# A change to a kernel

A Trainium2 kernel in Tile. Each change is traced through the code before it is run; then its result is given, and at the end why.

## The inputs

From the reference program:

~~~python
D_MODEL = 1024
BATCH = 1
SEQ = 1024
DEPTH = 2
N_MIXERS = 2
N_A = (DEPTH + 1) // 2
N_B = DEPTH // 2
N_META = 16
EXPAND = 2
E_CONV = EXPAND * D_MODEL
CONV_WIDTH = 3
E_MLSTM = EXPAND * D_MODEL
N_HEADS = 4
DV = E_MLSTM // N_HEADS
DK = DV // 2
QK = N_HEADS * DK
CHUNK = 64
RMS_EPS = 1e-6
kernel_name = "hybrid_shortconv_mlstm_interleaved"
_drawn_inputs = setup_inputs
def setup_inputs(seed: int = 0) -> dict:
    key = jax.random.key(seed)
    ks = jax.random.split(key, 12)
    f32 = jnp.float32
    x = jax.random.normal(ks[0], (BATCH, SEQ, D_MODEL), f32)
    meta_tokens = jax.random.normal(ks[1], (N_META, D_MODEL), f32)
    norm_w = 1.0 + 0.05 * jax.random.normal(ks[2], (DEPTH, D_MODEL), f32)
    conv_in_w = jax.random.normal(ks[3], (N_A, D_MODEL, 4 * E_CONV), f32) * D_MODEL ** -0.5
    conv_w = jax.random.normal(ks[4], (N_A, CONV_WIDTH, E_CONV), f32) * CONV_WIDTH ** -0.5
    conv_out_w = jax.random.normal(ks[5], (N_A, E_CONV, D_MODEL), f32) * E_CONV ** -0.5
    n_in = 2 * QK + 3 * E_MLSTM + 2 * N_HEADS
    mlstm_in_w = jax.random.normal(ks[6], (N_B, D_MODEL, n_in), f32) * D_MODEL ** -0.5
    i_bias = 0.1 * jax.random.normal(ks[7], (N_B, N_HEADS), f32)
    f_bias = jnp.linspace(3.0, 6.0, N_HEADS, dtype=f32)[None, :] + 0.1 * jax.random.normal(ks[8], (N_B, N_HEADS), f32)
    mlstm_gate_b = jnp.concatenate([i_bias, f_bias], axis=-1)
    mlstm_head_norm_w = 1.0 + 0.05 * jax.random.normal(ks[9], (N_B, E_MLSTM), f32)
    mlstm_out_w = jax.random.normal(ks[10], (N_B, E_MLSTM, D_MODEL), f32) * E_MLSTM ** -0.5
    final_norm_w = 1.0 + 0.05 * jax.random.normal(ks[11], (D_MODEL,), f32)
    return {"x": x, "meta_tokens": meta_tokens, "norm_w": norm_w, "conv_in_w": conv_in_w,
            "conv_w": conv_w, "conv_out_w": conv_out_w, "mlstm_in_w": mlstm_in_w,
            "mlstm_gate_b": mlstm_gate_b, "mlstm_head_norm_w": mlstm_head_norm_w,
            "mlstm_out_w": mlstm_out_w, "final_norm_w": final_norm_w}
def setup_inputs(seed=0):
    import zlib
    import numpy as np
    out = dict(_drawn_inputs(seed))
    spreads = {}
    factors = {'mlstm_head_norm_w': 4.128}
    for name, (base, spread) in spreads.items():
        noise = np.random.default_rng([zlib.crc32(name.encode()), seed]).standard_normal(out[name].shape)
        drawn = base * np.exp(spread * noise) if base else spread * noise
        out[name] = __import__('jax').numpy.asarray(drawn.astype(out[name].dtype))
    for name, factor in factors.items():
        out[name] = (out[name] * factor).astype(out[name].dtype)
    return out
~~~

## The kernel

This version passes the check below. Parts that the changes do not touch are left out, as marked.

~~~python
from contextlib import ExitStack
from copy import copy
from functools import partial
import concourse.bass as bass
import concourse.tile as tile
from concourse import bass_isa, mybir
from concourse._compat import with_exitstack
F32 = mybir.dt.float32
F16 = mybir.dt.float16
I32 = mybir.dt.int32
AF = mybir.ActivationFunctionType
ALU = mybir.AluOpType
# ... lines 13 to 17 left out
KT = D // P
# ... lines 19 to 21 left out
TH = TOK // 2
# ... lines 23 to 29 left out
HALF = 512
# ... lines 31 to 37 left out
OPS = ("P1", "P2", "P6", "P5", "P7", "P3", "P4")
# ... lines 39 to 42 left out
def trunk(ctx, tc, hx, wci, wco, wqk, wv, woz, wg, wmo, cw, nw, gb, hnw, fnw, out):
    nc = tc.nc
    const = ctx.enter_context(tc.tile_pool(name="const", bufs=1))
    small = ctx.enter_context(tc.tile_pool(name="small", bufs=4))
    wraw = ctx.enter_context(tc.tile_pool(name="wraw", bufs=3))
    wsum = ctx.enter_context(tc.tile_pool(name="wsum", bufs=2))
# ... lines 49 to 75 left out
    def split(dst, raw, s, eng=None, only=("hi", "lo")):
        hi, lo = dst
# ... lines 78 to 87 left out
    class Unit:
        def __init__(self, src, name, a21=False, layer=None, plain=False):
            self.src, self.name, self.a21, self.layer, self.plain, self.left = src, name, a21, layer, plain, 5
            self.ops, self.r, self.mx, self.rooms, self.sums, self.raws = {}, None, None, {}, [], None
        def put(self, raw, names, tag, only=("hi", "lo")):
# ... lines 93 to 97 left out
            for i, x in enumerate(names):
                self.ops[x] = pair(t, slice(None), i)
        def load(self, which=(0, 1)):
            self.r = self.r or [None, None]
            for i in which:
                r = self.raws[i] if self.raws else wraw.tile([P, 2, 512], F32, tag="raw", name=f"r{i}_{self.name}")
                nc.sync.dma_start(r, self.src[:, 2 * i : 2 * i + 2])
                self.r[i] = r
        def largest(self, which=(0, 1)):
# ... lines 107 to 115 left out
        def scales(self):
# ... lines 117 to 122 left out
                self.sums.append(wsum.tile([P, 2, 512], F32, tag="sum", name=f"s{i}_{self.name}"))
# ... lines 124 to 127 left out
        def operands(self, step, *only):
            only = only or ("hi", "lo")
            if step == "a":
                self.put(self.r[0], ("P1", "P2"), step, only)
            elif step == "b":
                self.put(self.sums[0], ("P6", "P5"), step, only)
            elif step == "c":
                self.put(self.sums[1], ("P7", "P3"), step, only)
            elif self.a21:
                self.put(self.r[1], ("A21", "P4"), step, only)
            else:
                self.put(self.r[1][:, 1:2, :], ("P4",), step, only)
        def stages(self):
            if self.plain:
                for stage in (self.load, self.largest, self.scales):
                    stage()
                    yield
                self.put(self.r[0], ("P1", "P2"), "a")
                yield
                self.put(self.r[1], ("A21", "P4"), "d")
                yield
                return
            if self.r is None:
                self.load()
            if self.mx is None:
                self.largest()
            self.scales()
# ... lines 155 to 157 left out
            for step in "abcd":
                self.operands(step)
# ... lines 160 to 164 left out
            raw = wraw.tile([P, 2, 512], F32, tag="raw", name=f"raw_{self.name}")[:, 0, :]
# ... lines 166 to 197 left out
    class Operands:
        def __init__(self, groups, spare=None, s=None, t1=0):
            self.first = t1
# ... lines 201 to 205 left out
        def hi(self, x, i, gs=None):
            for g in gs or range(len(self.q)):
                o, q = self.dst[g][x][0], self.q[g][i]
                if self.s is None:
                    nc.scalar.copy(o, q)
                else:
                    nc.scalar.activation(o, q, AF.Identity, scale=self.s)
        def lo(self, x, i, gs=None, eng=None):
# ... lines 214 to 227 left out
        def t1(self, eng=None, gs=None):
            self.sub(self.first, 1, 0, eng, gs)
        def t2(self, eng=None):
            self.sub(4, 3, self.first, eng)
        def t3(self, eng=None):
            self.sub(1, 3, 1, eng)
        def t4(self, eng=None):
            self.sub(2, 2, 4, eng)
    def moving_ops(groups, s, eng=None):
        u = Operands(groups, None, s)
        u.put("P1", 0)
        u.put("P2", 2)
        u.t1()
        u.put("P3", 3)
        u.t3(eng)
        u.t2()
        u.put("P6", 4)
        u.put("P5", 0)
        u.put("P7", 1)
        u.t4(eng)
        u.put("P4", 2)
# ... lines 249 to 322 left out
        def __init__(self, tmp, acc, n, blocks, name, sums=None):
# ... lines 324 to 356 left out
    class Normed:
# ... lines 358 to 368 left out
        def gain(self, x, gs=(0, 1)):
            for q, hv, w in self.tiles(x, gs):
                nc.scalar.activation(q, hv, AF.Identity, scale=w)
        def scale(self, x, rs, gs=(0, 1), eng=None):
# ... lines 373 to 377 left out
    class Squares:
# ... lines 379 to 383 left out
        def square(self):
# ... lines 385 to 413 left out
    with ExitStack() as l0:
# ... lines 415 to 422 left out
            return psum.tile([P, 2, 512], F32, tag="acc", name=name)
# ... lines 424 to 429 left out
        uo0 = [[tuple(p.tile([P, 2, TH], F16, name=f"u0_{r}_{x}_{i}") for x in ("hi", "lo")) for i in range(len(OPS))] for r, p in enumerate((kept_pool, ub_b))]
# ... lines 431 to 441 left out
        with ExitStack() as n0:
            nt = pool(n0, "nt0")
            b12 = tuple(nt.tile([P, 4, TH], F16, name=f"b12_{x}") for x in ("hi", "lo"))
            u32 = Normed(nt, 0, cols, "a")
            u = Operands(
                [
                    (q, {"B12": pair(b12, slice(None), slice(2 * r, 2 * r + 2)), **dict(zip(OPS, uo0[r]))})
                    for r, q in enumerate(u32.quarters)
                ],
                u32.spare,
            )
            rstds = [Rstd(nt, flat(acc_tile(f"psn{nh}")), TH // 5, 5, f"a{nh}") for nh in range(2)]
            held = [u32.quarters[kt % 2][kt // 4 * 2 + 1][:, kt // 2 % 2] for kt in range(KT)]
# ... lines 455 to 459 left out
            def total(nh, kts):
                for kt in kts:
                    rstds[nh].add(held[kt], range(5), kt == KT - 1)
            def product(name, *terms):
                acc = acc_tile(f"{name}_xc0")
                for n, (a, b) in enumerate(terms):
                    feed(
                        spans(acc), lambda kt: pair(unit.ops[a], slice(None), slice(kt * P, (kt + 1) * P)),
# ... lines 468 to 470 left out
            with by_hand(mybir.EngineType.PE):
# ... lines 472 to 481 left out
                rstds[0].root()
# ... lines 483 to 485 left out
                rs0 = rstds[0].back()
                u32.scale(0, rs0, (0,))
# ... lines 488 to 492 left out
                u32.gain(2, (1,))
                squares(1, (6, 7))
                u32.scale(0, rs0, (1,))
                plus(6, 7)
                u32.scale(2, rs0, (1,), nc.gpsimd)
                total(1, (5, 7))
                step()
                u.hi("P1", 0)
                rstds[1].root()
                u.lo("P1", 0)
                u.hi("P2", 2, (1,))
                rs1 = rstds[1].back()
            with by_hand():
                u.lo("P2", 2, (1,), nc.gpsimd)
                u32.scale(2, rs0, (0,))
                u.hi("P2", 2, (0,))
                u.lo("P2", 2, (0,))
# ... lines 510 to 512 left out
                c11 = product("c11", ("P1", "P1"), ("P2", "P2"))
                c21 = product("c21", ("A21", "P1"), ("P4", "P2"))
                u32.gain(3)
                u32.scale(3, rs1, eng=nc.gpsimd)
                u32.scale(1, rs1)
                u.hi("B12", 1)
                u.lo("B12", 1)
                u.hi("P3", 3)
                u.lo("P3", 3)
                c22 = product("c22", ("A21", "B12"), ("P4", "P3"))
                c12 = product("c12", ("P1", "B12"), ("P2", "P3"))
# ... lines 524 to 530 left out
                u.hi("P6", 4)
                u.lo("P6", 4)
                step()
                u.hi("P5", 0)
                u.lo("P5", 0)
# ... lines 536 to 538 left out
                u.t4(nc.gpsimd)
                u.hi("P7", 1)
                u.lo("P7", 1)
                step()
                step()
                u.hi("P4", 2)
                u.lo("P4", 2)
        tmp = pool(t0, "tmp0")
        gt = tuple(tmp.tile([P, 7, 2, TH], F16, name=f"g_{x}") for x in ("hi", "lo"))
        def project(name, on11, on12, on21, on22):
            unit = take(name)
            ops = unit.ops
# ... lines 551 to 553 left out
            def run(x, acc, fresh):
                i = OPS.index(x)
                feed(spans(acc), lambda kt: pair(ops[x], slice(None), slice(kt * P, (kt + 1) * P)), lambda kt, c: pair(uo0[kt // 2][i], slice(None), kt % 2, c), 4, fresh)
            x = acc_tile(f"x_{name}")
            w = acc_tile(f"w_{name}")
            run("P1", x, True)
            p1 = copy_out(x, ds, "p1", name)
            run("P2", w, True)
            on11(w, ds, p1)
            step()
            run("P6", x, False)
            u2 = copy_out(x, ds, "u2", name)
            run("P5", w, True)
            p5 = copy_out(w, ds, "p5", name)
            step()
            run("P7", x, False)
# ... lines 570 to 572 left out
            run("P3", w, False)
            on12(w, ds, u2)
            step()
            run("P4", x, False)
# ... lines 577 to 579 left out
        def conv_tile(j, g, between):
# ... lines 581 to 594 left out
            if j == NJ - 1:
                for un in range(2):
                    units[f"co3_{un}"].largest()
# ... lines 598 to 617 left out
        class Lane:
            def __init__(self, ops, new, pieces, quarter):
                self.ops, self.new, self.pieces, self.quarter = ops, new, pieces, quarter
        def add_product(name, groups, inv_g, copies, hook=None, direct_in=None, order=None):
            by_products = isinstance(inv_g, dict)
            taken = {}
            for un, gi in order or [(un, gi) for un in range(2) for gi in range(len(groups))]:
                lanes = groups[gi]
                if un not in taken:
                    unit = units.pop(f"{name}_{un}") if by_products else take(f"{name}_{un}")
                    taken[un] = unit.ops, None if by_products else times(unit.inv, inv_g, f"ds_{name}_{un}")
# ... lines 629 to 631 left out
                ops, ds = taken[un]
                if by_products:
                    ds = inv_g[un, gi]
                def run(op, lanes, accs, fresh):
                    for lane, acc in zip(lanes, accs):
                        for pieces in lane.pieces(acc):
                            for n in range(6):
                                (q, kt), passes = ((n // 2, n % 2), ((0, 0), (1, 0), (0, 1))) if by_products else ((n % 3, n // 3), PASSES)
                                a, b = passes[q]
                                for o, m, cols, opens in pieces:
                                    mm(
                                        o, ops[op][a][:, kt * 256 + m * P : kt * 256 + (m + 1) * P], lane.ops[op][b][:, kt, cols],
                                        fresh and opens and n == 0, n == 5,
                                    )
                                    fill()
# ... lines 647 to 659 left out
                def done(i, *quarters):
                    if hook:
                        hook(un, gi, i, [(nh, lane.quarter(un, mh, nh)) for mh, nh in quarters for lane in lanes])
                    elif i in ("P2", "P5", "P3"):
                        step()
                x, w = tiles("x"), tiles("w")
                run("P1", lanes, x, True)
                via_copy(lanes, x, 0, 0, "p1")
                done("P1")
                run("P2", lanes, w, True)
                direct(lanes, w, 0, 0)
                done("P2", (0, 0))
                run("P6", lanes, x, False)
                via_copy(lanes, x, 0, 1, "u2")
                done("P6")
                if len(lanes) == 1 and not order:
                    w = tiles("v")
                run("P5", lanes, w, True)
                direct(lanes, w, 1, 1)
                done("P5")
                run("P7", lanes, x, False)
                via_copy(lanes, x, 1, 1, "u3")
                done("P7", (1, 1))
                run("P3", lanes, w, False)
                direct(lanes, w, 0, 1)
                done("P3", (0, 1))
                run("P4", lanes, x, False)
                direct(lanes, x, 1, 0)
                done("P4", (1, 0))
        def whole_lane(ops, m):
            return Lane(
                ops, lambda name: used(acc_tile(name)),
# ... lines 692 to 694 left out
        def part_lane(ops, split):
            n = split[0].stop - split[0].start
            return Lane(
                ops, lambda name: acc_tile(name)[:, :, :n],
# ... lines 699 to 711 left out
        def group_ops(G, g32, mxg):
            s, inv = block_scale(mxg, WT, f"g{G}")
            if G == 3:
                flat = g32.rearrange("p e a n -> p e (a n)")
                for cs, ops in zip(SPLIT0, part_ops):
                    moving_ops([([flat[:, 2 * kh : 2 * kh + 2, c] for kh in range(2) for c in cs], ops)], s, nc.gpsimd)
# ... lines 718 to 725 left out
        for j in range(NJ):
# ... lines 727 to 730 left out
            if j == NJ - 1:
                early = pool(ahead, "ahead", side="right")
                for un in range(2):
                    unit = units[f"co3_{un}"]
                    unit.raws = [early.tile([P, 2, 512], F32, name=f"early_{un}_{i}") for i in range(2)]
                    unit.load()
# ... lines 737 to 751 left out
        uo = tuple(ub.tile([P, 7, 4, HALF], F16, name=f"u1_{x}") for x in ("hi", "lo"))
# ... lines 753 to 757 left out
        free = [t for ops in uo0[0] for t in ops]
# ... lines 759 to 777 left out
        def plain(ops, mh, kt, sl=slice(0, P)):
            x = (("P1", "P2"), ("A21", "P4"))[mh][kt // 4]
            o = (kt % 4) * P
            return pair(ops[x], slice(None), slice(o + sl.start, o + sl.stop))
        def meta_products(ops, pm, opened=False):
            for mh in range(2):
                for kt in range(KT):
                    w = plain(ops, mh, kt)
                    first, last = mh == 0 and kt == 0, mh == 1 and kt == KT - 1
                    mm(pm[:, mh * 48 : (mh + 1) * 48], w[0], um[:, kt, :], first and not opened, False)
                    mm(pm[:, mh * 48 : mh * 48 + NMETA], w[1], um[:, kt, 0:NMETA], False, last)
# ... lines 789 to 805 left out
            dec = room[:, : SEQ - CHUNK].rearrange("p (c n) -> p c n", c=NC - 1)
            nc.sync.dma_start(room[:, : SEQ - CHUNK], i_d[hd : hd + 1, NMETA + CHUNK :].partition_broadcast(P))
            return dec
        def room(x):
            t = uo[0][:, OPS.index(x)]
            return t[:, 0:2], t[:, 2:4]
        units["co3_1"].rooms = {"a": room("P7"), "b": room("P4"), "c": room("P3"), "d": room("P6")}
        ds3 = {}
        for un in range(2):
            unit = units[f"co3_{un}"]
            if un == 0:
                ready("co3_0")
            else:
                unit.scales()
                for i in range(4):
                    unit.sum(i)
                unit.operands("a")
                unit.operands("d")
            ds = times(unit.inv, invs[3], f"ds_co3_{un}")
            for part in range(2):
                ds3[un, part] = ds
        ahead.close()
        g_unit = take("g")
        dsg = times(g_unit.inv, inv_u[1], "dsg")
        nt = pool(l0, "nt1", side="right")
        sqs = [Squares(nt, 264 - 8 * part, f"b{part}") for part in range(2)]
        u32 = Normed(nt, 1, halves, "b", [x.room.rearrange("p a b n -> p (a b n)")[:, : 2 * HALF].rearrange("p (a n) -> p a n", a=2) for x in sqs])
        u = Operands(
            [(q, {x: pair(uo, slice(None), i, slice(2 * r, 2 * r + 2)) for i, x in enumerate(OPS)}) for r, q in enumerate(u32.quarters)],
            u32.spare,
        )
        m32 = nt.tile([P, KT, NMETA], F32, name="m32")
        k_unit, q_unit, v_unit = units.pop("k0"), units.pop("q0"), units["v0_0"]
        k_unit.load()
        q_unit.load((0,))
        pool_, vector = nc.gpsimd, nc.vector
        rstds, rs, at = [None, None], [None, None], [None, None]
        def square(part):
            sqs[part].square()
        def add(part, eng):
            sqs[part].add(eng)
        def totals(part, nh, then=None, behind=0):
            if rstds[part] is None:
                rstds[part] = Rstd(nt, flat(acc_tile(f"psm{part}")), (88, 128)[part], (6, 4)[part], f"b{part}")
            fillers.extend([lambda: None] * behind)
            for nh in (nh,) if then is None else (nh, then):
                fillers.extend(sqs[part].total(rstds[part], nh))
        def rooted(part):
            while fillers:
                fill()
            rstds[part].root()
        def spread(part):
            at[part] = rstds[part].spread()
        def copied(part):
            rs[part] = nt.tile([P, at[part].shape[1]], F32, name=f"rs_b{part}")
            nc.scalar.copy(rs[part], at[part])
        def tokens(t, part):
            return t[:, NMETA:] if part == 0 else t
        def scale(x, part, gs, eng=None):
            u32.scale(x, tokens(rs[part] if eng else at[part], part), gs, eng)
        def meta_columns():
            nc.gpsimd.tensor_tensor(out=m32, in0=h[:, :, meta], in1=rs[0][:, None, meta].broadcast_to([P, KT, NMETA]), op=ALU.mult)
            nc.gpsimd.tensor_tensor(out=m32, in0=m32, in1=nws[1][:, :, None].broadcast_to([P, KT, NMETA]), op=ALU.mult)
            split((um[:, :, 0:NMETA], um[:, :, 32 : 32 + NMETA]), m32, None)
        def table(func=AF.Sqrt):
            nc.scalar.activation(root, eps, func)
        k_sum, q_sum = k_unit.sum, q_unit.sum
        first, second, both = (0,), (1,), (0, 1)
        co3 = units["co3_1"].operands
        plan = {
            (0, 0, "P2"): [(square, 0), (k_unit.largest, (0,))],
            (0, 0, "P6"): [(table,)],
            (0, 0, "P5"): [(k_unit.largest, (1,))],
            (0, 0, "P7"): [(co3, "b", "hi")],
            (0, 0, "P3"): [(square, 0), (square, 0)],
            (0, 0, "P4"): [(k_unit.scales,), (square, 0), (co3, "b", "lo")],
            (1, 0, "P1"): [(add, 0, pool_), (co3, "c", "hi")],
            (1, 0, "P2"): [(square, 0), (co3, "c", "lo")],
            (1, 0, "P5"): [(add, 0, pool_)],
            (1, 0, "P7"): [(add, 0, vector)],
# ... lines 886 to 904 stand in the diff
            for act, *given in plan.get((un, part, name), ()):
                act(*given)
        with by_hand(mybir.EngineType.PE):
            add_product(
                "co3", [[part_lane(o, c)] for o, c in zip(part_ops, SPLIT0)], ds3, copy_two, hook,
                lambda un, part, tag: un == part == 1 and tag == "u3", [(un, part) for part in range(2) for un in range(2)],
            )
            acc = {x: acc_tile(f"{x}0") for x in "qk"}
            pg = acc_tile("pg")
            def gate_terms(o, terms, first, last):
                w = g_unit.w
                for i, (kt, hi, lo) in enumerate(terms):
                    mm(o, w[:, kt, :], hi, first and i == 0, False)
                    fill()
                    mm(o[:64], w[:, kt, 0:64], lo, False, last and i == len(terms) - 1)
                    fill()
            def gates_of(c, x, k0, first=False, last=False):
                gate_terms(pg[:, c], [(k0 + k, *pair(u_ops[x], slice(None), k)) for k in range(4)], first, last)
            unit_of = {"k": k_unit, "q": q_unit}
            def run(which, x, i, fresh=False):
                ops = unit_of[which].ops[x]
                feed(
                    [(acc[which][:, i], slice(None))], lambda kt: pair(ops, slice(None), slice(kt * P, (kt + 1) * P)),
                    lambda kt, c: pair(u_ops[x], slice(None), kt, c), 4, fresh,
                )
            def copy_acc(which, i, t):
                nc.scalar.activation(t, acc[which][:, i], AF.Identity, scale=qkv)
            def axpy(which, i, t):
                nc.vector.scalar_tensor_tensor(out=t, in0=acc[which][:, i], scalar=qkv, in1=t, op0=ALU.mult, op1=ALU.add)
            more = rs[0][:, :HALF]
            of = {("k", 0, 0): w_tiles[0], ("q", 0, 0): w_tiles[1], ("k", 1, 1): w_tiles[2], ("q", 1, 1): more, ("k", 0, 1): w_tiles[0], ("q", 0, 1): w_tiles[1]}
            def kept(which, mh, nh):
                v = of[which, mh, nh]
                keep(kept_at(which, mh, nh), v)
                if which == "q":
                    for c, run in ((1, slice(CHUNK, HALF)),) if nh == 0 else ((2, slice(0, CHUNK)), (3, slice(CHUNK, HALF))):
                        nc.scalar.copy(qd[c][:, mh], v[:, run])
# ... lines 942 to 964 stand in the diff
            copy_acc("q", 0, of["q", 0, 0])
            u.hi("P5", 0)
            run("k", "P2", 1, True)
            axpy("k", 1, of["k", 0, 0])
# ... lines 969 to 981 stand in the diff
            run("k", "P5", 1, True)
            copy_acc("k", 1, of["k", 1, 1])
            run("q", "P5", 1, True)
# ... lines 985 to 992 stand in the diff
            k_unit.rooms["d"] = [t[:, :1024].rearrange("p (a n) -> p a n", a=2) for t in sq_rooms[:2]]
            q_unit.rooms["d"] = [sq_rooms[2][:, i * 512 : (i + 1) * 512].rearrange("p (a n) -> p a n", a=1) for i in range(2)]
# ... lines 995 to 1001 stand in the diff
            gate, real = sqs[0].room.rearrange("p a b n -> p (a b n)")[: 32 + NH, :TOK], slice(NMETA, TOK)
            m, e_row, logf, b, i_row = (rows[i][:NH] for i in (0, 1, 3, 4, 5))
            ga = rows[3][32 : 32 + NH]
            zero, ne = rs[1][:NH, : CHUNK + NMETA], left[0][:NH, :NC]
            for cols, src in ((real, pg.rearrange("p c n -> p (c n)")), (meta, pgm)):
                nc.scalar.activation(gate[:, cols], src[: 32 + NH], AF.Identity, scale=dsg[: 32 + NH], bias=gb_sb[: 32 + NH])
                nc.vector.scalar_tensor_tensor(out=gate[:, cols], in0=src[64 : 96 + NH], scalar=dsg[: 32 + NH], in1=gate[:, cols], op0=ALU.mult, op1=ALU.add)
            logi, gf = gate[:NH], gate[32 : 32 + NH]
            u.hi("P4", 2)
# ... lines 1011 to 1018 stand in the diff
            nc.vector.memset(zero, 0.0)
            v_unit.scales()
            v_unit.sum(0)
            v_unit.sum(1)
            run("k", "P6", 0)
            copy_acc("k", 0, of["k", 0, 1])
            nc.scalar.activation(ga, ga, AF.Ln, bias=1.0)
            table(AF.Exp)
            axpy("k", 1, of["k", 0, 1])
            nc.vector.scalar_tensor_tensor(out=logf, in0=gf, scalar=0.0, in1=ga, op0=ALU.min, op1=ALU.subtract)
# ... lines 1029 to 1034 stand in the diff
            for s in seg:
                nc.vector.tensor_tensor_scan(out=b[:, s], data0=logf[:, s], data1=zero[:, : s.stop - s.start], initial=0.0, op0=ALU.add, op1=ALU.add)
            kept("k", 0, 1)
            v_unit.operands("a", "hi")
            run("k", "P7", 0)
            axpy("k", 0, of["k", 1, 1])
            nc.vector.tensor_tensor(out=e_row, in0=m, in1=b, op=ALU.subtract)
            nc.sync.dma_start(e_d, e_row)
            a_row, w_row = logi, gate[32 : 32 + NH]
            for c, s in enumerate(seg[: NC - 1]):
                nc.vector.tensor_scalar(out=ne[:, c : c + 1], in0=e_row[:, s.stop - 1 : s.stop], scalar1=-1.0, scalar2=None, op0=ALU.mult)
            nc.vector.tensor_tensor(out=a_row, in0=logi, in1=b, op=ALU.subtract)
            for s in seg[1:]:
                nc.scalar.activation(i_row[:, s], e_row[:, s], AF.Exp, scale=-1.0, bias=m[:, s.start - 1 : s.start])
            nc.sync.dma_start(i_d[:, seg[1].start :], i_row[:, seg[1].start :])
            dec = decays(0, left[1])
            run("q", "P7", 0)
            for c, s in enumerate(seg[: NC - 1]):
                nc.scalar.activation(w_row[:, s], a_row[:, s], AF.Exp, bias=ne[:, c : c + 1])
            axpy("q", 0, of["q", 1, 1])
            v_unit.operands("a", "lo")
            run("k", "P4", 0)
            keep_acc(kept_at("k", 1, 0), acc["k"][:, 0])
            kept("q", 0, 1)
            kept("k", 1, 1)
            for c in range(1, NC - 1):
                nc.sync.dma_start(decay[:, :, c - 1], i_d[:, seg[c].stop - 1].partition_broadcast(P))
            run("q", "P4", 0)
            nc.scalar.activation(qd[1][:, 1], acc["q"][:, 0, CHUNK:], AF.Copy, scale=QKV_SCALE)
            keep_acc(kept_at("q", 1, 0), acc["q"][:, 0])
            kept("q", 1, 1)
            pa = pg[:, 0].rearrange("p (b h) -> p b h", h=64)
            for i, (s0, sn) in enumerate(blocks[:8]):
                nc.tensor.transpose(pa[:sn, i, : 32 + NH], gate[:, s0 : s0 + sn], ident[: 32 + NH, : 32 + NH])
            pam = pg[:, 1, : 32 + NH]
            nc.tensor.transpose(pam[:NMETA], gate[:, meta], ident[: 32 + NH, : 32 + NH])
            for t, x in ((acol, slice(0, NH)), (wcol, slice(32, 32 + NH))):
                nc.vector.tensor_copy(t[:, :8, :], pa[:, :, x])
                nc.vector.tensor_copy(t[:NMETA, 8, :], pam[:NMETA, x])
            for c in range(1, NC):
                nc.gpsimd.tensor_tensor(out=qd[c], in0=qd[c], in1=dec[:, c - 1 : c].broadcast_to([P, 2, CHUNK]), op=ALU.mult)
            meta_keys(km, "k32_0")
            v_unit.sum(2)
            v_unit.sum(3)
            for step_ in "bcd":
                v_unit.operands(step_)
        ps0.close()
        psum = pool(l1, "ps1", bufs=4, space=PSUM)
    one = pool(l1, "one1")
    def acc_tile(name):
        return psum.tile([P, 512], F32, tag="acc", name=name)
    def s_tile(name):
        return psum.tile([P, 512], F32, tag="s", name=name)
    tmp = pool(l1, "tmp1")
    def w_tile(name):
        return tmp.tile([P, HALF], F32, tag="w", name=name, bufs=4)
    def project(name, sc, on11, on12, on21, on22, fresh_tile=w_tile, tokens_out=False, extra=None, during=None):
        unit = take(name)
        ops, s = unit.ops, unit.s
        ds = sc(unit)
        step()
        step()
        def run(x, acc, fresh):
            if not tokens_out:
                feed([(acc, slice(None))], lambda kt: pair(ops[x], slice(None), slice(kt * P, (kt + 1) * P)), lambda kt, c: pair(u_ops[x], slice(None), kt, c), 4, fresh)
                return
            for kt in range(4):
                for q, (a, b) in enumerate(PASSES):
                    for t in range(4):
                        mm(
                            acc[:, t * P : (t + 1) * P], u_ops[x][b][:, kt, t * P : (t + 1) * P], ops[x][a][:, kt * P : (kt + 1) * P],
                            fresh and kt == 0 and q == 0 and t == 0, kt == 3 and q == 2,
                        )
        def copy_out(acc, tag):
            t = fresh_tile(f"{tag}_{name}")
            nc.scalar.activation(t, acc, AF.Identity, scale=ds)
            return t
        x = acc_tile(f"x_{name}")
        w = acc_tile(f"w_{name}")
        def axpy(acc, t):
            nc.vector.scalar_tensor_tensor(out=t, in0=acc, scalar=ds, in1=t, op0=ALU.mult, op1=ALU.add)
            return t
        run("P1", x, True)
        p1 = copy_out(x, "p1")
        run("P2", w, True)
# ... lines 1120 to 1123 left out
        run("P6", x, False)
        u2 = copy_out(x, "u2")
        run("P5", w, True)
        p5 = copy_out(w, "p5")
        step()
        run("P7", x, False)
# ... lines 1130 to 1132 left out
        run("P3", w, False)
        on12(axpy(w, u2))
        step()
        run("P4", x, False)
        on21(x, ds)
        if extra:
            extra(ops)
# ... lines 1140 to 1150 left out
    def q_or_k(hd, which, ip=None):
# ... lines 1152 to 1166 left out
        def meta_k(ops):
            pm = s_tile(f"km{hd}")[:, :96]
            meta_products(ops, pm)
# ... lines 1170 to 1203 left out
        hi, lo = t[0:NMETA, cols], t[64 : 64 + NMETA, cols]
# ... lines 1205 to 1211 left out
    def values(hd, at, during):
        v = tuple(at.tile([P, 8, DV], F16, name=f"v{x}_{hd}") for x in ("hi", "lo"))
        kv = small.tile([P, 2], F32, tag="kv", name=f"kv{hd}", bufs=2)
        for un in range(2):
# ... lines 1216 to 1219 left out
            def meta_v(ops):
                pm = s_tile(f"vm{hd}_{un}")[:48, : 2 * P]
                for mh in range(2):
                    for kt in range(KT):
                        w = plain(ops, mh, kt)
                        o = slice(mh * P, (mh + 1) * P)
                        first, last = mh == 0 and kt == 0, mh == 1 and kt == KT - 1
                        mm(pm[:, o], um[:, kt, :], w[0], first, False)
# ... lines 1228 to 1247 left out
        km = small.tile([P, 1], F32, tag="km", name=f"km{hd}", bufs=2)
        nc.vector.tensor_tensor(out=km, in0=kv[:, 0:1], in1=kv[:, 1:2], op=ALU.min)
        fix = small.tile([P, 2], F32, tag="fix", name=f"fix{hd}", bufs=2)
        nc.vector.reciprocal(fix, kv)
        nc.vector.tensor_scalar(out=fix, in0=fix, scalar1=km, scalar2=None, op0=ALU.mult)
        return v, km, fix
    class Attention:
# ... lines 1255 to 1282 left out
            t = tuple(self.at.tile([P, 2, CHUNK], F16, tag=f"qd{x}", name=f"qd{x}{self.hd}_{c}", bufs=2) for x in ("hi", "lo"))
# ... lines 1284 to 1306 left out
            p = tuple(at.tile([P, CHUNK + P], F16, tag=f"p{x}", name=f"p{x}{hd}_{c}", bufs=3) for x in ("hi", "lo"))
# ... lines 1308 to 1338 left out
            t = tuple(at.tile([P, 2, DV], F16, tag=f"st{x}", name=f"st{x}{hd}_{c}", bufs=2) for x in ("hi", "lo"))
# ... lines 1340 to 1381 left out
        def run(self, v, km, fix):
            self.state(v, 0)
            self.own(v, 0)
            self.weights(2)
            self.numerators(0, fix)
            self.state(v, 1)
            self.decayed_queries(2)
            self.own(v, 1)
            self.earlier(1)
            self.numerators(1, fix)
            self.weights(3)
            self.state(v, 2)
            self.decayed_queries(3)
            self.own(v, 2)
            self.earlier(2)
            self.numerators(2, fix)
            self.norms(0, km)
            self.own(v, 3)
            self.earlier(3)
            self.numerators(3, fix)
        def norms(self, half, km):
# ... lines 1403 to 1420 left out
            nc.scalar.activation(den, den, AF.Square, scale=km)
# ... lines 1422 to 1442 left out
        def run(self, which, un, during=None):
            name = f"{'oz'[which]}{self.hd}_{un}"
            fn = AF.Silu if which else AF.Sigmoid
            def done(mh, nh):
                def f(t):
                    nc.scalar.activation(t, t, fn)
                    self.apply(which, un, mh, nh, t)
                return f
            def done_acc(acc, ds):
                t = self.zt(f"f_{name}")
                nc.scalar.activation(t, acc, fn, scale=ds)
                self.apply(which, un, 1, 0, t)
            project(name, lambda unit: unit.ds, done(0, 0), done(0, 1), done_acc, done(1, 1), fresh_tile=self.zt, during=during)
    qk = score_units(0, q_unit.s, k_unit.s)
# ... lines 1457 to 1460 left out
        nc.scalar.activation(t, acc, AF.Identity, scale=ds)
        return t
    def whole_lane(ops, m):
        return Lane(
            ops, acc_tile, lambda acc: [[(acc, m, slice(None), True)]],
            lambda un, mh, nh: h[:, mh * 4 + un * 2 + m, halves[nh]],
        )
    def part_lane(ops, split):
        return Lane(
            ops, lambda name: acc_tile(name).rearrange("p (a n) -> p a n", a=2),
# ... lines 1471 to 1473 left out
    def last_products(gates, zp, gp):
# ... lines 1475 to 1483 left out
        ops, ds = unit.ops, unit.ds
        units[f"mo{hd}_0"].rooms = {"b": room("P1", 0), "c": room("P1", 1), "d": room("P5", 0)}
        step()
        def run(x, acc, fresh):
            feed([(acc, slice(None))], lambda kt: pair(ops[x], slice(None), slice(kt * P, (kt + 1) * P)), lambda kt, c: pair(u_ops[x], slice(None), kt, c), 4, fresh)
# ... lines 1489 to 1499 left out
        for part, g, (spare, first) in ((1, gt1, rooms32("P6", 0)), (0, gt0, rooms32("P3", 0))):
            ops_g = {x: tuple(g[:, y, i] for y in range(2)) for i, x in enumerate(OPS)}
            gs[part] = Operands([([n32[part][:, 2 * kh : 2 * kh + 2, i * n : (i + 1) * n] for kh in range(2) for i in range(2)], ops_g)], [spare], t1=5)
            gs[part].q[0].append(first)
        places = [qd[c] for c in range(1, NC)] + rooms32("P7", 0)
        sums = {}
        squares = [r for x in ("P2", "P4") for r in rooms32(x, 0)]
# ... lines 1507 to 1509 left out
        rstds = {p: Rstd(fq, s_tile(f"rf{p}"), 128, 4, f"f{p}", psf[:, 16 * p :]) for p in parts}
        adds = {0: [], 1: []}
        def square(part, quarter, by_ones=False):
# ... lines 1513 to 1526 left out
        def total(part, nh, term=None):
            term = sums[part, nh] if term is None else term
            for m in range(2):
                rstds[part].add(term[:, m], range(2 * nh, 2 * nh + 2), m == 1)
# ... lines 1531 to 1534 left out
        def gain(part, kt, nh=None):
            for k in (kt, kt + 1):
                o = place(k, slice(part * HALF, (part + 1) * HALF) if nh is None else quarter(part, nh))[:, 0]
                nc.scalar.activation(o, o, AF.Identity, scale=fnw_sb[:, k : k + 1])
# ... lines 1539 to 1546 left out
        with by_hand(mybir.EngineType.PE):
            following = units[f"mo{hd}_1"]
            following.load()
            x, w = acc_tile("x_z_last"), acc_tile("w_z_last")
            run("P1", x, True)
            p1 = copy_out(x, "p1")
            run("P5", w, True)
# ... lines 1554 to 1556 left out
            run("P6", x, False)
# ... lines 1558 to 1560 left out
            run("P3", w, False)
# ... lines 1562 to 1564 left out
            run("P7", x, False)
# ... lines 1566 to 1568 left out
            run("P2", v, True)
# ... lines 1570 to 1574 left out
            run("P4", x, False)
# ... lines 1576 to 1579 left out
            gs[1].put("P1", 0)
            gs[1].put("P2", 2)
            ds_of = {(0, 0): times(units[f"mo{hd}_0"].inv, inv1, "ds_last_00")}
            gs[1].put("P6", 4)
# ... lines 1584 to 1586 left out
            def put(part, name):
                gs[part].put(name, {"P1": 0, "P2": 2, "P6": 4, "P5": 5, "P7": 1, "P3": 3, "P4": 2}[name])
# ... lines 1589 to 1600 left out
            def squares_of(part, n):
                for _ in range(n):
                    square(part, todo[part].pop(0))
            def finish1():
                for nh in range(2):
                    total(1, nh, sums[1, nh])
                rstds[1].root()
            cols1 = slice(HALF, 2 * HALF)
            def back1():
                rs_part1.append(rstds[1].back(spots[1][:, :HALF]))
# ... lines 1611 to 1618 left out
            pool_, vector = nc.gpsimd, nc.vector
            plan = {
                (0, 0, "P1"): [(put, 1, "P5"), (gate,), (gs[1].t4, pool_), (gates.magnitude, 2, 0)],
                (0, 0, "P2"): [(put, 1, "P7")],
                (0, 0, "P6"): [(put, 1, "P3")],
                (0, 0, "P5"): [(gates.magnitude, 3, 0), (put, 1, "P4"), (scale0,)],
                (0, 0, "P7"): [(put, 0, "P1"), (gs[0].t2, pool_), (put, 0, "P2"), (gs[0].t3, pool_)],
                (0, 0, "P3"): [(put, 0, "P6"), (gs[0].t4, pool_)],
                (0, 0, "P4"): [(put, 0, "P5")],
                (0, 1, "P1"): [(put, 0, "P7")],
                (0, 1, "P2"): [(put, 0, "P3")],
                (0, 1, "P6"): [(following.largest_in, 3)],
                (0, 1, "P5"): [(scales_1,), (put, 0, "P4")],
                (0, 1, "P7"): [(step,)],
                (0, 1, "P3"): [(step,)],
                (0, 1, "P4"): [],
                (1, 0, "P1"): [(step,)],
                (1, 0, "P2"): [(step,), (squares_of, 1, 1)],
                (1, 0, "P6"): [(squares_of, 1, 2)],
                (1, 0, "P5"): [(squares_of, 1, 2), (add, 1, pool_)],
                (1, 0, "P7"): [(nc.scalar.activation, root, eps, AF.Sqrt), (squares_of, 1, 1), (add, 1, vector), (add, 1, vector)],
                (1, 0, "P3"): [(squares_of, 1, 1), (add, 1, vector)],
                (1, 0, "P4"): [(squares_of, 0, 2), (squares_of, 1, 1), (add, 1, vector)],
                (1, 1, "P1"): [(add, 1, vector), (squares_of, 0, 2), (gain, 1, 0)],
                (1, 1, "P2"): [(add, 0, pool_), (add, 0, pool_), (squares_of, 0, 1), (gain, 1, 4)],
                (1, 1, "P6"): [(finish1,), (gain, 0, 0)],
                (1, 1, "P5"): [(back1,), (gain, 0, 2, 0), (add, 0, vector), (half, 2)],
                (1, 1, "P7"): [(half, 3), (gain, 0, 4), (add, 0, vector), (total, 0, 0)],
                (1, 1, "P3"): [(half, 6), (gain, 0, 6, 1)],
                (1, 1, "P4"): [],
            }
            def hook(un, gi, name, quarters):
                if (un, gi) == (1, 1) and name != "P2":
                    for q in quarters:
                        square(0, q, name != "P7")
# ... lines 1654 to 1663 left out
            r = rstds[0]
# ... lines 1665 to 1667 left out
            gain(0, 2, 1)
# ... lines 1669 to 1686 left out
    for hd in range(NH):
        with ExitStack() as st:
            ac = pool(st, f"ac{hd}")
            with ExitStack() as st2:
# ... lines 1691 to 1696 left out
                v, km, fix = values(hd, at, (att.weighted_keys, ahead))
                att.run(v, km, fix)
# ... lines 1699 to 1701 left out
            gates.run(0, 0, lambda: att.norms(1, km))
# ... lines 1703 to 1711 left out
            gt = tuple(gp.tile([P, 7, 2, HALF], F16, name=f"mg{x}_{hd}") for x in ("hi", "lo"))
# ... lines 1713 to 1769 left out
~~~

## The check

Each version is built for the chip and then run in the instruction-level simulator with its race detector on. The run must end, and the outputs must be finite and agree with the reference within bounds. A version can fail by a data race, a semaphore race, a deadlock, NaN or inf, wrong values, a read of memory that it has not written, or a refusal by the build. The simulator fills memory that was never written with NaN and refuses most reads of bytes that still belong to an earlier tile. Tile gives a tile its slot at its first write; tiles of one tag take their slots in the order in which the code first writes them, while other ready work may be reordered; a deadlock over slots is found when the kernel is built.

## Change 1, to the kernel above

~~~diff
--- before.py
+++ after.py
@@ -886,19 +886,19 @@
             (1, 0, "P3"): [(square, 0), (square, 0)],
             (1, 0, "P4"): [(square, 0), (add, 0, vector), (add, 0, vector), (totals, 0, 1, 0, 20)],
             (0, 1, "P1"): [(u32.gain, 2, first), (k_sum, 0), (k_sum, 1)],
-            (0, 1, "P2"): [(k_unit.operands, "a"), (q_unit.load, (1,)), (square, 1), (u32.gain, 2, second), (q_unit.largest, (0,)), (k_sum, 2)],
+            (0, 1, "P2"): [(k_unit.operands, "a"), (q_unit.load, (1,)), (square, 1), (q_unit.largest, (0,)), (k_sum, 2)],
             (0, 1, "P6"): [(rooted, 0), (k_sum, 3)],
             (0, 1, "P5"): [(spread, 0), (copied, 0), (scale, 0, 0, first), (scale, 2, 0, first, pool_)],
-            (0, 1, "P7"): [(u.hi, "P1", 0, first), (scale, 0, 0, second), (scale, 2, 0, second, pool_), (q_unit.largest, (1,))],
-            (0, 1, "P3"): [(square, 1), (square, 1), (u.hi, "P1", 0, second), (u.lo, "P1", 0, first)],
-            (0, 1, "P4"): [(square, 1), (u.lo, "P1", 0, second), (meta_columns,), (q_unit.scales,)],
-            (1, 1, "P1"): [(u.hi, "P2", 2, first), (add, 1, pool_)],
-            (1, 1, "P2"): [(square, 1), (u.hi, "P2", 2, second), (add, 1, pool_)],
-            (1, 1, "P6"): [(u.lo, "P2", 2, first, pool_), (k_unit.operands, "b")],
-            (1, 1, "P5"): [(add, 1, vector)],
-            (1, 1, "P7"): [(q_unit.operands, "a", "hi"), (u.lo, "P2", 2, second, pool_)],
+            (0, 1, "P7"): [(scale, 0, 0, second), (u.hi, "P1", 0, first)],
+            (0, 1, "P3"): [(square, 1), (square, 1), (u.lo, "P1", 0, first)],
+            (0, 1, "P4"): [(scale, 2, 0, second)],
+            (1, 1, "P1"): [(square, 1), (u.hi, "P1", 0, second), (add, 1, pool_)],
+            (1, 1, "P2"): [(u.lo, "P1", 0, second), (square, 1), (u.hi, "P2", 2, first), (meta_columns,)],
+            (1, 1, "P6"): [(u.hi, "P2", 2, second), (add, 1, pool_), (u.lo, "P2", 2, first)],
+            (1, 1, "P5"): [(add, 1, vector), (q_unit.largest, (1,))],
+            (1, 1, "P7"): [(u.lo, "P2", 2, second), (q_unit.scales,)],
             (1, 1, "P3"): [(totals, 1, 0, None, 4), (square, 1), (square, 1), (add, 1, vector)],
-            (1, 1, "P4"): [(square, 1), (q_unit.operands, "a", "lo"), (totals, 1, 1, 0)],
+            (1, 1, "P4"): [(square, 1), (q_unit.operands, "a"), (totals, 1, 1, 0)],
         }
         def hook(un, part, name, quarters):
             sqs[part].quarters += quarters
@@ -942,23 +942,17 @@
             rooms = [[cpp.tile([P, 528], F32, tag="cp", name=f"c_{x}{i}").bitcast(F16)[:, :1024].rearrange("p (a n) -> p a n", a=2) for i in range(2)] for x in "kq"]
             k_unit.rooms["c"], q_unit.rooms["c"] = rooms
             gates_of(0, "P1", 0, first=True)
-            k_unit.operands("c")
             q_sum(0)
             q_sum(1)
-            u32.gain(3, first)
+            run("k", "P1", 0, True)
             rooted(1)
-            u32.gain(3, second)
+            u32.gain(3, both)
             gates_of(0, "P2", 4, last=True)
-            q_sum(2)
-            q_sum(3)
-            q_unit.operands("b")
+            copy_acc("k", 0, of["k", 0, 0])
             spread(1)
             copied(1)
             scale(1, 1, both)
             scale(3, 1, both, pool_)
-            run("k", "P1", 0, True)
-            q_unit.operands("c")
-            copy_acc("k", 0, of["k", 0, 0])
             run("q", "P1", 0, True)
             u.t1(gs=first)
             u.t1(gs=second)
@@ -969,13 +963,16 @@
             u.t3(pool_)
             u.t2()
             run("q", "P2", 1, True)
+            k_unit.operands("b")
             u.hi("P3", 3)
             u.lo("P5", 0)
             axpy("q", 1, of["q", 0, 0])
             kept("k", 0, 0)
-            u.hi("P6", 4)
+            q_unit.operands("b")
             u.lo("P3", 3)
             kept("q", 0, 0)
+            q_sum(2)
+            q_sum(3)
             pgm = rstds[1].acc[:, 512 : 512 + NMETA]
             gate_terms(pgm, [(k, um[:, k, 0:NMETA], um[:, k, 32 : 32 + NMETA]) for k in range(KT)], True, True)
             gates_of(1, "P1", 0, first=True)
@@ -985,8 +982,12 @@
             gates_of(1, "P5", 0)
             gates_of(1, "P3", 4, last=True)
             copy_acc("q", 1, of["q", 1, 1])
+            u.hi("P6", 4)
+            u.t4(pool_)
+            k_unit.operands("c")
+            q_unit.operands("c")
             u.lo("P6", 4)
-            u.t4(pool_)
+            run("k", "P3", 1)
             u.hi("P7", 1)
             u.lo("P7", 1)
             sq_rooms = [nt.tile([P, 2, 264], F32, tag="sq", name=f"d_{i}", bufs=3).rearrange("p a n -> p (a n)").bitcast(F16) for i in range(3)]
@@ -995,7 +996,6 @@
             k_unit.operands("d")
             q_unit.operands("d")
             v_unit.load()
-            run("k", "P3", 1)
             rows = [t.rearrange("p a b c n -> p (a b c n)") for t in u32.rooms]
             left = [t[:, 3 * TOK :] for t in rows]
             rows = [t[:, i * TOK : (i + 1) * TOK] for t in rows for i in range(3)]
@@ -1011,8 +1011,6 @@
             u.lo("P4", 2, eng=pool_)
             nc.scalar.activation(ga, gf, AF.Abs)
             run("q", "P3", 1)
-            km = rstds[1].acc[:, 512 + 128 : 512 + 128 + 96]
-            meta_products(k_unit.ops, km, True)
             nc.scalar.activation(ga, ga, AF.Exp, scale=-1.0)
             table(AF.Ln)
             v_unit.largest()
@@ -1029,6 +1027,8 @@
             nc.vector.tensor_tensor_scan(out=m, data0=logf, data1=logi, initial=0.0, op0=ALU.add, op1=ALU.max)
             nc.sync.dma_start(m_d, m)
             run("q", "P6", 0)
+            km = rstds[1].acc[:, 512 + 128 : 512 + 128 + 96]
+            meta_products(k_unit.ops, km, True)
             copy_acc("q", 0, of["q", 0, 1])
             axpy("q", 1, of["q", 0, 1])
             seg = [slice(0 if c == 0 else NMETA + c * CHUNK, NMETA + (c + 1) * CHUNK) for c in range(NC)]
~~~

### Trace

1. Hunks in order.
 - Plan hunk: `(u32.gain, 2, second)` goes. `(scale, 2, 0, second, pool_)` becomes `(scale, 2, 0, second)` at (0,1,P4). The hi/lo splits of P1 and P2, `meta_columns`, `q_unit.largest` and `q_unit.scales` move later. `k_unit.operands, "b"` leaves (1,1,P6). `q_unit.operands "a"` is issued whole at (1,1,P4).
 - Second hunk: `k_unit.operands("c")`, `q_sum(2)`, `q_sum(3)`, `q_unit.operands("b")` and `("c")` leave; `run("k","P1",0,True)` and its copy move ahead. This touches tags `sum` and `acc`.
 - Third: `k_unit.operands("b")`, `q_unit.operands("b")`, `q_sum(2)` and `q_sum(3)` enter here; `u.hi("P6", 4)` leaves.
 - Fourth: `u.hi("P6",4)`, `u.t4(pool_)`, `k_unit.operands("c")`, `q_unit.operands("c")` and `run("k","P3",1)` enter.
 - Fifth: the old `run("k","P3",1)` goes.
 - Sixth and seventh: `km` and `meta_products` move behind `run("q","P6",0)`; PSUM tile psm1.

2. Does anything read quarter 2, second, before it is written, now that its gain is gone? The body of `scale` is left out. The layer-0 code prints both forms: `u32.gain(2, (1,))` precedes `u32.scale(2, rs0, (1,), nc.gpsimd)`, while `u32.scale(1, rs1)` and `u32.scale(2, rs0, (0,))` have no printed gain before them. The new call drops the gain and the engine together, like `(scale, 0, 0, second)`. The printed evidence points to the engine-less form applying the weight itself.

3. That call now reads `at[0]`, by `rs[part] if eng else at[part]`. The data comes from `spread(0)`, at (0,1,P5), so it is written two products earlier. If this is PSUM, VectorE may read it, and one PSUM tensor input is allowed. The former GpSimd form needed the SBUF copy `rs[0]`, and no GpSimd operand in PSUM is introduced. If the `acc` tiles rotate, psm0's successor would be first written after this read in the code. Nothing fails there.

4. P1 and P2 splits. P1 second: scale at (0,1,P7), hi at (1,1,P1), lo at (1,1,P2). P2 first: scaled on pool at (0,1,P5), hi at (1,1,P2), lo at P6. P2 second: scale at (0,1,P4), hi at P6, lo at P7. All come before `gates_of(0, "P1", 0, first=True)`, which is the first printed matmul on u. `meta_columns` follows `copied(0)`, so `rs[0]` is written; `um` is first read by the `pgm` gate terms, later.

5. q order: `largest (0,)` at (0,1,P2), `largest (1,)` at (1,1,P5), `scales` at (1,1,P7), `operands "a"` at (1,1,P4). `load (1,)` stays at (0,1,P2). Each reader follows its writer.

6. The `sum` tag: `wsum = ... bufs=2`, and `scales` appends `wsum.tile([P, 2, 512], F32, tag="sum")`, one per i. `operands` reads `self.sums[0]` for "b" and `self.sums[1]` for "c".
 - First trips: `k_sum` 0 and 1 at (0,1,P1), 2 at P2, 3 at P6. The v unit's sum 0,1 / 2,3 grouping suggests two calls per tile. k holds both slots: s0 and s1.
 - Before the change: k "b" at (1,1,P6) ends the reads of k.s0, k "c" ends those of k.s1, and only then come `q_sum(0)` and `q_sum(1)`. q.s0 finds a free slot when it is reached.
 - After the change: `q_sum(0)` is issued while neither "b" nor "c" of k has been. Both slots are still owed readers. The first write of q.s0 has to wait for a release, and that comes at the earliest from `k_unit.operands("b")`, which stands behind `run("q", "P2", 1, True)`.

7. Does that wait close a cycle? Reading "b" of k does not itself need q's sum. If the scheduler may lift k "b" over `q_sum(0)`, it resolves. The region is under `with by_hand(mybir.EngineType.PE)`; the helper's body is left out, as is `sum`'s engine. If issue order is held on the compute engines, follow it:
 - Sum on GpSimd: `scale(3, 1, both, pool_)` stands behind `q_sum(0)` on that queue. `u.t2()` is `self.sub(4, 3, self.first, eng)` and uses quarter 3, so it waits for that scale. k "b" stands behind `u.t2()`. If the split's lo half shares an engine with t2, k "b" waits for t2, t2 for the scale, the scale for `q_sum(0)`, and `q_sum(0)` for k "b". This is a ring.
 - Sum on VectorE: `q_sum(0)` stands directly ahead of the lo half of k "b" on the same queue, which is strict FIFO. That is a ring too, if the split uses VectorE.

8. The second pair repeats it: `q_sum(2)` first writes q.s1, and the slot of k.s1 is released only by `k_unit.operands("c")`, issued later, after `u.t4(pool_)`. In the first pair, both slots are k's.

9. Is the region order-keeping? The code gives hints only: the plan places each ACT, VectorE and GpSimd call between products, and the old order never issued a sum before the operand that frees its slot. `q_unit.load, (1,)` does wait on later work, since raw has 3 slots and k's r0 may still be read by `k_sum(2)`. That is a DMA on the sync queue, however, and holds no compute queue. It is therefore no proof that compute may be reordered.

10. Fourth and fifth hunks: k "c" goes to the `cp` rooms, assigned earlier, and precedes `run("k","P3",1)`. `u.lo("P3", 3)` precedes it too. `u.hi("P6", 4)` precedes `u.t4`, which reads quarter 4, so it only reads it. `u.lo("P6", 4)` after t4 also reads quarter 4; by the name `sub(2, 2, 4)`, t4 writes 2.

11. `km` is columns 640 to 736 of psm1 and `pgm` columns 512 to 528: the same bank. `opened=True` leaves out first_mm. The pgm terms opened the bank, and their bit clearing covers the bank on the quadrants written, per the Trainium skill's PSUM page. The km columns are clear, so they overwrite first and accumulate afterwards. No printed first_mm into that bank falls in between. k's P1, P2, A21 and P4 are still held: `meta_products` is itself a reader of them.

12. `acc` tiles at the end: psm1, k, q and pg make 4. pg is first written before k, as before. `run("k","P1",0,True)` ahead of `rooted(1)` needs only u's P1 and k's "a", both done.

13. Weighing: data, operand legality and PSUM bits close on the printed lines. What stays open is `q_sum(0)` issued against two `sum` slots whose readers come later. If `by_hand` holds the compute engines to the written order, the build finds a slot deadlock. If it holds only TensorE, k "b" can be lifted and the version passes. The forecast is a deadlock over the `sum` slots, found at the build.

Verdict before the run: it deadlocks (chance of passing: 34 in 100).

### Result

The version deadlocked.

~~~text
DeadlockException: Deadlock detected!
Tile r0_v0_0_10251 (needed by I-10252, InstDMACopy from kernel.py::104) is waiting for a slot of tag 'raw' of pool 'wraw' (bufs=3); all of that tag's slots are held by r0_q0_9469, r1_k0_9467, r1_q0_9753.
Tile s0_q0_10034 (needed by I-10035, InstTensorTensor from kernel.py::127) is waiting for a slot of tag 'sum' of pool 'wsum' (bufs=2); all of that tag's slots are held by s0_k0_9729, s2_k0_9758.
If the tiles on a line above must be live at the same time, raise bufs= for their tag or give some of them another tag.
  line 1765, in kernel: with tile.TileContext(nc, schedule_with_timeline_sim=True) as tc:
~~~

## Trying a fix

Steps 6 to 8 found it: `s0_q0_10034` waits while `s0_k0_9729` and `s2_k0_9758` hold both `sum` slots; waiting `r0_v0_0_10251` likely follows. Each q sum pair must follow the k operand freeing its slot: "b", then "c", as `q_sum(3)` likely still reads q's first sum.

~~~diff
--- before.py
+++ after.py
@@ -943,6 +943,4 @@
             k_unit.rooms["c"], q_unit.rooms["c"] = rooms
             gates_of(0, "P1", 0, first=True)
-            q_sum(0)
-            q_sum(1)
             run("k", "P1", 0, True)
             rooted(1)
@@ -969,9 +967,9 @@
             axpy("q", 1, of["q", 0, 0])
             kept("k", 0, 0)
+            q_sum(0)
+            q_sum(1)
             q_unit.operands("b")
             u.lo("P3", 3)
             kept("q", 0, 0)
-            q_sum(2)
-            q_sum(3)
             pgm = rstds[1].acc[:, 512 : 512 + NMETA]
             gate_terms(pgm, [(k, um[:, k, 0:NMETA], um[:, k, 32 : 32 + NMETA]) for k in range(KT)], True, True)
@@ -986,4 +984,6 @@
             u.t4(pool_)
             k_unit.operands("c")
+            q_sum(2)
+            q_sum(3)
             q_unit.operands("c")
             u.lo("P6", 4)
~~~

`k_unit.operands("b")` now precedes the first q sum and `k_unit.operands("c")` the second, so two `sum` slots suffice even if q's first sum stays live until `q_sum(3)`. The three raw tiles named stay held longer, but `v_unit.load()` comes after all their printed readers. The remaining risk is a fault in left-out lines, such as the operand rooms, or a race or wrong value that the deadlock hid; a pass is the likelier outcome. Chance of passing: 80 in 100.

The patched version passed the check.

The pass confirms that the patched order fits two `sum` slots; nothing ran on a chip. The patch cures the fault, giving up the early q sums. "Each q sum pair must follow" "b", then "c" is too strong: "c" could also free the first pair's slot. The move behind "c" rests on a guess at `sum`'s left-out body and was not tested alone. By the same rule, returning k "b" to `(1, 1, "P6")` should also mend the first pair; that was not run. The try's "The three raw tiles named stay held longer" goes too far: the last printed readers of `r1_k0_9467` and `r1_q0_9753` are the two "d" operands, which the patch leaves in place.

## Why change 1 failed

A tile takes its slot at its first write, and that slot is released only after the holder's last reader; a first write issued ahead of every such reader can close a ring, found at the build. The slot at the first write and the finding at the build come from the check's text; the message shows both slots still held by k's tiles, whose operands come later in the code. Before the change, k "b" at `(1, 1, "P6")` and k "c" ahead of `q_sum(0)` kept these lines safe.

On a chip. The build stops while the instructions are being ordered, so no program exists and nothing reaches a chip.

The trace in hindsight. The forecast was right, by the real cause. Step 6 decided it, and its guess of two sum calls per tile is borne out by the tile names in the message.

False steps:
- Step 1, "The hi/lo splits of P1 and P2" and `q_unit.largest` "move later": not all do. `(u.lo, "P1", 0, first)` stays at `(0, 1, "P3")`, the lo halves of P2 stay at `(1, 1, "P6")` and `(1, 1, "P7")` and only lose `pool_`, and `(q_unit.largest, (0,))` stays at `(0, 1, "P2")`.
- Step 3, "written two products earlier": from P5 to P4 is three products (P7, P3, P4).
- Step 6, that `scales` appends the `sum` tiles: the message numbers `s0_q0_10034` directly before `I-10035`, which needs it, while `q_unit.scales` stands at `(1, 1, "P7")`, well ahead of `q_sum(0)`. With the names s0 and s2, this points to `sum`, whose definition is left out, as the maker of the tiles. The tile that the step calls s1 of k is `s2_k0_9758`.
- Step 7, "directly ahead of the lo half of k "b"": `axpy("k", 1, of["k", 0, 0])`, an `nc.vector` instruction, stands between.

Steps 2, 3, 7, 8, 9, 10 and 12 rested on left-out bodies or pool sizes. The result settles step 9's doubt: k "b" was not lifted over `q_sum(0)`. It does not name step 7's engine. Step 8's second pair was not reached; in the patched version k "c" precedes `q_sum(2)`, so whether that pair alone would have deadlocked stays open.

To carry over. When a change delays the readers of a rotating tile, or moves a first write of its tag ahead of them, count the tag's slots at that write. If all are held, at least one holder's last reader must be able to run without waiting for that write, whether through data or through an engine's order; issuing the reader before the write is the plain way to see to that.
